# Down-projection schedule: sixteen seven-product quadruples per column pair, with the residual fetches moved to match

A Trainium2 kernel in raw Bass, reviewed for correctness before it was run.

## The reference

~~~python
import jax, jax.numpy as jnp
from jax import lax
import numpy as np
D_MODEL = 2048
BATCH = 1
SEQ = 256
DEPTH = 1
CHUNK = 64
EPS = 1e-6
ATTN_HEADS = 16
ATTN_KV_HEADS = 2
ATTN_HEAD_DIM = 64
ATTN_GROUP = ATTN_HEADS // ATTN_KV_HEADS
ATTN_WIDTH = ATTN_HEADS * ATTN_HEAD_DIM
ATTN_KV_WIDTH = ATTN_KV_HEADS * ATTN_HEAD_DIM
WINDOW = 128
WINDOW_CHUNKS = WINDOW // CHUNK
HG_WIDTH = D_MODEL - ATTN_WIDTH
HG_EXPAND = 128
HG_HEADS = HG_WIDTH // HG_EXPAND
HG_KEY_DIM = HG_EXPAND
HG_VAL_DIM = HG_WIDTH // HG_HEADS
HG_KEY_WIDTH = HG_HEADS * HG_KEY_DIM
D_MIX = ATTN_WIDTH + HG_WIDTH
D_FF = 5632
CONV_WIDTH = 3
SPLIT_SIZES = (ATTN_WIDTH, ATTN_KV_WIDTH, ATTN_KV_WIDTH, HG_KEY_WIDTH, HG_KEY_WIDTH, HG_WIDTH, HG_WIDTH)
SPLIT_POINTS = tuple(int(s) for s in np.cumsum(SPLIT_SIZES)[:-1])
D_IN_PROJ = int(sum(SPLIT_SIZES))
kernel_name = "hybrid_swa_hgrn2_convffn"
def rms_norm(x, gain):
    xf = x.astype(jnp.float32)
    y = xf * lax.rsqrt(jnp.mean(xf * xf, axis=-1, keepdims=True) + EPS)
    return (y * gain.astype(jnp.float32)).astype(x.dtype)
def alibi_slopes(n_heads):
    return jnp.asarray(np.array([2.0 ** (-8.0 * (h + 1) / n_heads) for h in range(n_heads)], dtype=np.float32))
def sliding_window_attention(q, k, v, q_gain, k_gain, sinks):
    B, S = q.shape[0], q.shape[1]
    nc = S // CHUNK
    qc = rms_norm(q.reshape(B, nc, CHUNK, ATTN_KV_HEADS, ATTN_GROUP, ATTN_HEAD_DIM), q_gain)
    kc = rms_norm(k.reshape(B, nc, CHUNK, ATTN_KV_HEADS, ATTN_HEAD_DIM), k_gain)
    vc = v.reshape(B, nc, CHUNK, ATTN_KV_HEADS, ATTN_HEAD_DIM)
    def band(t):
        tp = jnp.pad(t, ((0, 0), (WINDOW_CHUNKS - 1, 0), (0, 0), (0, 0), (0, 0)))
        return jnp.concatenate([tp[:, j:j + nc] for j in range(WINDOW_CHUNKS)], axis=2)
    kb, vb = band(kc), band(vc)
    scores = jnp.einsum('bnqhgd,bnkhd->bnhgqk', qc, kb).astype(jnp.float32) * (ATTN_HEAD_DIM ** -0.5)
    chunk_idx = jnp.arange(nc)
    q_pos = chunk_idx[:, None] * CHUNK + jnp.arange(CHUNK)[None, :]
    k_pos = (chunk_idx[:, None] - (WINDOW_CHUNKS - 1)) * CHUNK + jnp.arange(WINDOW)[None, :]
    dist = jnp.abs(q_pos[:, :, None] - k_pos[:, None, :]).astype(jnp.float32)
    valid = k_pos >= 0
    slopes = alibi_slopes(ATTN_HEADS).reshape(ATTN_KV_HEADS, ATTN_GROUP)
    scores = scores - slopes[None, None, :, :, None, None] * dist[None, :, None, None, :, :]
    scores = jnp.where(valid[None, :, None, None, None, :], scores, -1e30)
    sink = jnp.broadcast_to(sinks.astype(jnp.float32).reshape(1, 1, ATTN_KV_HEADS, ATTN_GROUP, 1, 1),
                            scores.shape[:-1] + (1,))
    probs = jax.nn.softmax(jnp.concatenate([scores, sink], axis=-1), axis=-1)[..., :-1]
    out = jnp.einsum('bnhgqk,bnkhd->bnqhgd', probs.astype(vb.dtype), vb)
    return out.reshape(B, S, ATTN_WIDTH)
def hgrn2(q, f, i, g, lower_bound, norm_gain):
    B, S = q.shape[0], q.shape[1]
    nc = S // CHUNK
    out_dtype = q.dtype
    qf = jax.nn.silu(q.astype(jnp.float32))
    forget = lower_bound + (1.0 - lower_bound) * jax.nn.sigmoid(f.astype(jnp.float32))
    kf = 1.0 - forget
    log_f = jnp.log(forget)
    def to_chunks(t, d):
        return t.reshape(B, nc, CHUNK, HG_HEADS, d).transpose(1, 0, 3, 2, 4)
    xs = (to_chunks(qf, HG_KEY_DIM), to_chunks(kf, HG_KEY_DIM),
          to_chunks(log_f, HG_KEY_DIM), to_chunks(i.astype(jnp.float32), HG_VAL_DIM))
    causal = jnp.tril(jnp.ones((CHUNK, CHUNK), dtype=bool))
    def step(state, inp):
        q_c, k_c, lf_c, v_c = inp
        b = jnp.cumsum(lf_c, axis=-2)
        rel = b[..., :, None, :] - b[..., None, :, :]
        decay = jnp.exp(jnp.where(causal[:, :, None], rel, -jnp.inf))
        scores = jnp.einsum('bhtd,bhsd,bhtsd->bhts', q_c, k_c, decay)
        intra = jnp.einsum('bhts,bhsv->bhtv', scores, v_c)
        inter = jnp.einsum('bhtd,bhdv->bhtv', q_c * jnp.exp(b), state)
        b_last = b[..., -1:, :]
        new_state = (jnp.exp(b_last)[..., 0, :, None] * state
                     + jnp.einsum('bhsd,bhsv->bhdv', k_c * jnp.exp(b_last - b), v_c))
        return new_state, intra + inter
    state0 = jnp.zeros((B, HG_HEADS, HG_KEY_DIM, HG_VAL_DIM), jnp.float32)
    _, ys = lax.scan(step, state0, xs)
    o = ys.transpose(1, 0, 3, 2, 4).reshape(B, S, HG_HEADS, HG_VAL_DIM)
    o = rms_norm(o, norm_gain)
    o = o * jax.nn.silu(g.astype(jnp.float32)).reshape(B, S, HG_HEADS, HG_VAL_DIM)
    return o.reshape(B, S, HG_WIDTH).astype(out_dtype)
def conv_ffn(h, w_up, conv_w, conv_b, w_down):
    S = h.shape[1]
    u = h @ w_up
    up = jnp.pad(u, ((0, 0), (CONV_WIDTH - 1, 0), (0, 0)))
    u = sum(conv_w[j] * up[:, j:j + S] for j in range(CONV_WIDTH)) + conv_b
    a, b = jnp.split(u, 2, axis=-1)
    return (jax.nn.silu(a) * b) @ w_down
def setup_inputs(seed: int = 0) -> dict:
    key = jax.random.key(seed)
    ks = jax.random.split(key, 16)
    nrm = jax.random.normal
    return {
        "x": nrm(ks[0], (BATCH, SEQ, D_MODEL), jnp.float32),
        "attn_norm": 1.0 + 0.02 * nrm(ks[1], (DEPTH, D_MODEL), jnp.float32),
        "w_in": nrm(ks[2], (DEPTH, D_MODEL, D_IN_PROJ), jnp.float32) * D_MODEL ** -0.5,
        "q_norm": 1.0 + 0.02 * nrm(ks[3], (DEPTH, ATTN_HEAD_DIM), jnp.float32),
        "k_norm": 1.0 + 0.02 * nrm(ks[4], (DEPTH, ATTN_HEAD_DIM), jnp.float32),
        "attn_sinks": 0.5 * nrm(ks[5], (DEPTH, ATTN_HEADS), jnp.float32),
        "hg_lb_logits": 0.5 * nrm(ks[6], (DEPTH + 1, HG_KEY_WIDTH), jnp.float32),
        "hg_norm": 1.0 + 0.02 * nrm(ks[7], (DEPTH, HG_VAL_DIM), jnp.float32),
        "w_out": nrm(ks[8], (DEPTH, D_MIX, D_MODEL), jnp.float32) * D_MIX ** -0.5,
        "ffn_norm": 1.0 + 0.02 * nrm(ks[9], (DEPTH, D_MODEL), jnp.float32),
        "w_ffn_up": nrm(ks[10], (DEPTH, D_MODEL, 2 * D_FF), jnp.float32) * D_MODEL ** -0.5,
        "ffn_conv_w": nrm(ks[11], (DEPTH, CONV_WIDTH, 2 * D_FF), jnp.float32) * CONV_WIDTH ** -0.5,
        "ffn_conv_b": 0.01 * nrm(ks[12], (DEPTH, 2 * D_FF), jnp.float32),
        "w_ffn_down": nrm(ks[13], (DEPTH, D_FF, D_MODEL), jnp.float32) * D_FF ** -0.5,
    }
def reference(x, attn_norm, w_in, q_norm, k_norm, attn_sinks, hg_lb_logits, hg_norm, w_out,
              ffn_norm, w_ffn_up, ffn_conv_w, ffn_conv_b, w_ffn_down):
    lower_bounds = jnp.cumsum(jax.nn.softmax(hg_lb_logits.astype(jnp.float32), axis=0), axis=0)
    for l in range(DEPTH):
        h = rms_norm(x, attn_norm[l])
        p = h @ w_in[l]
        aq, ak, av, hq, hf, hi, hg = jnp.split(p, SPLIT_POINTS, axis=-1)
        attn_out = sliding_window_attention(aq, ak, av, q_norm[l], k_norm[l], attn_sinks[l])
        hg_out = hgrn2(hq, hf, hi, hg, lower_bounds[l], hg_norm[l])
        mix = jnp.concatenate([attn_out, hg_out], axis=-1)
        x = x + mix @ w_out[l]
        h = rms_norm(x, ffn_norm[l])
        x = x + conv_ffn(h, w_ffn_up[l], ffn_conv_w[l], ffn_conv_b[l], w_ffn_down[l])
    return x
_drawn_inputs = setup_inputs
def setup_inputs(seed=0):
    import zlib
    import numpy as np
    out = dict(_drawn_inputs(seed))
    spreads = {}
    factors = {'attn_norm': 3.967,
     'q_norm': 8.0,
     'k_norm': 8.0,
     'attn_sinks': 8.0,
     'hg_norm': 6.236,
     'ffn_norm': 11.593,
     'ffn_conv_b': 24.499}
    for name, (base, spread) in spreads.items():
        noise = np.random.default_rng([zlib.crc32(name.encode()), seed]).standard_normal(out[name].shape)
        drawn = base * np.exp(spread * noise) if base else spread * noise
        out[name] = __import__('jax').numpy.asarray(drawn.astype(out[name].dtype))
    for name, factor in factors.items():
        out[name] = (out[name] * factor).astype(out[name].dtype)
    return out
~~~

## The kernel before

This version passed the check below.

Parts that the change does not touch are left out, as marked.

~~~python
import concourse.bass as bass
from concourse import mybir
from contextlib import ExitStack
F32 = mybir.dt.float32
F32R = mybir.dt.float32r
I32 = mybir.dt.int32
ACT = mybir.ActivationFunctionType
ALU = mybir.AluOpType
AX = mybir.AxisListType.X
P = 128
D_MODEL, SEQ, CHUNK = 2048, 256, 64
EPS = 1e-6
HEADS, KV_HEADS, HEAD_DIM = 16, 2, 64
HG_HEADS, HG_DIM = 8, 128
D_FF, CONV = 5632, 3
KT = D_MODEL // P
KT_FF = D_FF // P
TT = SEQ // P
RING = 4
HALF_UNIT = 512
FREE = 1
BANK_PAIRS = 2
GC = 256
GT = 512
Q_GROUPS = HEADS * HEAD_DIM // GC
PAIRS = HG_HEADS // 2
COL_Q, COL_KV = 0, HEADS * HEAD_DIM
COL_HQ = COL_KV + 2 * KV_HEADS * HEAD_DIM
COL_HF = COL_HQ + HG_HEADS * HG_DIM
COL_HI = COL_HF + HG_HEADS * HG_DIM
COL_HG = COL_HI + HG_HEADS * HG_DIM
BLOCK = 4
LEVELS = [4, 8, 16, 32, 64]
MASKED_LEVELS = LEVELS[:-1]
NARROW = 32
NL = len(LEVELS)
HALF = P // 2
UP_GROUPS = D_FF // GC
OUT_GROUPS = D_MODEL // GT
COLUMN_TILES = [slice(0, HALF), slice(HALF, P)]
NARROW_TILES = [slice(k, k + NARROW) for k in range(0, P, NARROW)]
CHUNKS = KT // 4
Q_F0 = 1 + Q_GROUPS
QUADS_OUT = KT // 8
Q_OUT = Q_F0 + 4 * PAIRS
Q_UP = Q_OUT + QUADS_OUT * OUT_GROUPS
Q_DOWN = Q_UP + 2 * UP_GROUPS
QUADRUPLES = KT_FF // 2
COLUMN_PAIRS = OUT_GROUPS // 2
PATTERNS = ["CCCCSSSSSDSSSSSDSSSSSc", "CcSSDSSSSSDSSSSSDSSSCc"]
KINDS = "".join(PATTERNS)
SEVENS = PATTERNS[0].count("S")
SEVEN_AT = [[at for at, kind in enumerate(pattern) if kind == "S"] for pattern in PATTERNS]
EIGHT_AT = [[at for at, kind in enumerate(pattern) if kind != "S"] for pattern in PATTERNS]
RESIDENT_SUMS = 14
PARKED_SUMS = SEVENS - RESIDENT_SUMS
LAST_PARKED_TURN = 6
FIRST_PARKED_TURN = LAST_PARKED_TURN - PARKED_SUMS + 1
SEVEN_ORDER = [*range(FIRST_PARKED_TURN), *range(RESIDENT_SUMS, SEVENS), *range(FIRST_PARKED_TURN, RESIDENT_SUMS)]
K_PAIR_AT = [[SEVEN_ORDER[SEVEN_AT[pair].index(at)] if at in SEVEN_AT[pair] else SEVENS + EIGHT_AT[pair].index(at)
              for at in range(QUADRUPLES)] for pair in range(COLUMN_PAIRS)]
ADDED_BEHIND = (23, "a")
MERGE_BEHIND = [(22, "a"), (43, "b")]
OLD_RING = 4
SLOTS = 4
SMALL_SLOT = SLOTS - 1
def slots_in_turn():
    slot_of, turn = [None] * OLD_RING, 0
    for kind in KINDS[OLD_RING:]:
        if kind in "CD":
            slot_of.append(SMALL_SLOT)
        else:
            slot_of.append(turn % SMALL_SLOT)
            turn += 1
    return slot_of
SLOT_OF = slots_in_turn()
HI_SLOTS = 2
SUM_STEP = (13, 3)
SCRATCH = 1024
G_OUT = 0
G_UP = G_OUT + OUT_GROUPS
G_DOWN = G_UP + 2 * UP_GROUPS
KEYS = 2 * P
PENALTIES = 12
FAR = -1e34
ROW = P * 4
EXP_MAX = 2.0 ** 62
FORGET_MIN = 2.0 ** -63
def hybrid_layer(nc, x, attn_norm, w_in, q_norm, k_norm, sinks, lb_logits, hg_norm, w_out,
                 ffn_norm, w_up, conv_w, conv_b, w_down, out):
    ctx = ExitStack()
    with ctx:
        def sb(name, shape, dt=F32):
            return ctx.enter_context(nc.sbuf_tensor(name, shape, dt))
        def sem(name):
            return ctx.enter_context(nc.semaphore(name))
        def align_next(name):
            start = nc.sbuf_base + -nc.sbuf_base % 32
            if start % ROW:
                sb(name, [P, (-start % ROW) // 4])
        align_next("ahead_of_tiles")
        more_start = nc.sbuf_base
        sb("more_sums", [P, 14 * 256])
        xt = sb("xt", [P, TT, D_MODEL])
        xt_region = [nc.sbuf_base - TT * D_MODEL * 4, nc.sbuf_base]
        hs = sb("hs", [P, KT, 2 * SEQ], F32R)
        hs_region = [nc.sbuf_base - KT * 2 * SEQ * 4, nc.sbuf_base]
        raw = sb("raw", [P, RING, 1024])
        w_hi = sb("w_hi", [P, RING, 1024], F32R)
        w_lo = sb("w_lo", [P, RING, 1024], F32R)
        consts_start = nc.sbuf_base
        neg_sink = sb("neg_sink", [P, HEADS])
        sink = sb("sink", [P, HEADS])
        eps = sb("eps", [P, 1])
        N_SMALL = 2 * HG_HEADS + 3 + 2 * KT
        N_CONV = 2 * D_FF // P
        cols = sb("cols", [P, N_SMALL + (1 + CONV) * N_CONV])
        lb = sb("lb", [P, HG_HEADS])
        one_lb = sb("one_lb", [P, HG_HEADS])
        lb_t = sb("lb_t", [P, 4, HG_HEADS])
        qk_gain = sb("qk_gain", [P, 1])
        q_eps = sb("q_eps", [P, TT])
        q_scale = sb("q_scale", [P, 2, TT, 2])
        ss = sb("ss", [P, TT])
        ss_part = sb("ss_part", [P, TT, OUT_GROUPS])
        x_rms_row = sb("x_rms_row", [P, SEQ])
        neg_ss = sb("neg_ss", [P, TT])
        o_ss = sb("o_ss", [P, TT * 2])
        partial_of_p7 = nc.alloc_sbuf_tensor_at("partial_of_p7", [P, GT], F32, offset=consts_start)[:, :]
        assert consts_start + GT * 4 <= nc.sbuf_base
        X_GAIN = [0, KT]
        LB = 2 * KT
        Q_GAIN = LB + 2 * HG_HEADS
        K_GAIN = Q_GAIN + 1
        HG_GAIN = Q_GAIN + 2
        C_BIAS = N_SMALL
        def conv_col(tap):
            return N_SMALL + (1 + tap) * N_CONV
        def region(name, size):
            align_next("ahead_of_" + name)
            sb(name, [P, size // 4])
            return [nc.sbuf_base - size, nc.sbuf_base]
        def sb_at(place, name, shape, dt=F32):
            size = 4
            for n in shape[1:]:
                size *= n
            start = place[0]
            place[0] += size
            place[0] += -place[0] % ROW
            assert place[0] <= place[1], name
            return nc.alloc_sbuf_tensor_at(name, shape, dt, offset=start)
        early = region("early_region", 18 * ROW)
        place = list(early)
        ident = sb_at(place, "ident", [P, P])
        head_mean = sb_at(place, "head_mean", [P, P])
        all_mean = sb_at(place, "all_mean", [P, P])
        rows = sb_at(place, "rows", [P, 1 + 1 + CONV, P])
        small = region("small_region", 8448)
        place = list(small)
        level_mask = sb_at(place, "level_mask", [P, NL - 1, TT, HALF])
        block_mask = sb_at(place, "block_mask", [P, TT, P])
        tile_start = sb_at(place, "tile_start", [P, 2 * SEQ])
        dist = sb_at(place, "dist", [P, KEYS])
        place = list(small)
        U = sb_at(place, "U", [P, 2, SEQ + 2])
        C = sb_at(place, "C", [P, 2, 2, SEQ])
        large = region("large_region", KT_FF * 2 * SEQ * 4)
        place = list(large)
        mix = sb_at(place, "mix", [P, KT, 2 * SEQ], F32R)
        FE = sb_at(place, "FE", [P, 2, SEQ])
        setup_place = list(place)
        QE = sb_at(place, "QE", [P, 2, SEQ])
        GE = sb_at(place, "GE", [P, TT, GC])
        OG = sb_at(place, "OG", [P, TT, 2, P])
        V = sb_at(place, "V", [P, TT, 2 * P])
        SG = sb_at(place, "SG", [P, 2 * SEQ])
        SQ = sb_at(place, "SQ", [P, 2 * SEQ])
        RS = sb_at(place, "RS", [P, 2 * SEQ])
        ST = sb_at(place, "ST", [P, 2, 3, P])
        shared = list(place)
        K = sb_at(place, "K", [P, 2, SEQ])
        LF = sb_at(place, "LF", [P, 2 * SEQ])
        B = sb_at(place, "B", [P, 2 * SEQ])
        XK = sb_at(place, "XK", [P, NL, 2 * SEQ])
        QB = sb_at(place, "QB", [P, 2 * SEQ])
        KB = sb_at(place, "KB", [P, 2 * SEQ])
        twice_centre = sb_at(place, "twice_centre", [P, 2 * SEQ // BLOCK])
        ahead_of_e = list(place)
        E = sb_at(place, "E", [P, NL + 1, 2, 2 * SEQ // 2])
        penalty = sb_at(ahead_of_e, "penalty", [P, PENALTIES, KEYS])
        place = list(setup_place)
        apart = sb_at(place, "apart", [P, KEYS])
        place = [large[0] + KT // 2 * 2 * SEQ * 4, large[0] + KT * 2 * SEQ * 4]
        kz = sb_at(place, "kz", [P, KV_HEADS * 2, SEQ])
        vt = sb_at(place, "vt", [P, 3, P])
        QN = sb_at(place, "QN", [P, 2, SEQ])
        PR = sb_at(place, "PR", [P, 4, KEYS])
        top = sb_at(place, "top", [P, 4, TT])
        place = list(setup_place)
        PT = sb_at(place, "PT", [P, 2, 2, 2, 2, P])
        exp_sink = sb("exp_sink", [P, 2, TT, 4])
        den = sb("den", [P, 2, TT, 4])
        place = list(shared)
        squares = sb_at(place, "squares", [P, TT, D_MODEL])
        place = list(large)
        gated = sb_at(place, "gated", [P, KT_FF, 2 * SEQ], F32R)
        place = list(early)
        s_tiles = [(sb_at(place, f"s_hi{n}", [P, 3, P], F32R), sb_at(place, f"s_lo{n}", [P, 3, P], F32R))
                   for n in range(3)]
        place = [more_start, xt_region[1]]
        s_tiles += [(sb_at(place, f"s_hi{n}", [P, 3, P], F32R), sb_at(place, f"s_lo{n}", [P, 3, P], F32R))
                    for n in range(3, RESIDENT_SUMS - 1)]
        s_tiles.append((sb("s_hi_top", [P, 3, P], F32R), sb("s_lo_top", [P, 3, P], F32R)))
        at_the_end = gated[:, KT_FF - 2:KT_FF, 0:3 * P]
        s_tiles += [[at_the_end[:, n, :].rearrange("p (c m) -> p c m", m=P) for n in range(2)]] * PARKED_SUMS
        parked_sums = sb_at(list(small), "parked_sums", [P, PARKED_SUMS, 2, 3, P], F32R)
        sums_in_dram = nc.dram_tensor("s_parked", (P, PARKED_SUMS * 2 * 3 * P), F32)
        sums_in_dram_v = sums_in_dram.ap().rearrange("p (s n m) -> p s n m", n=2, m=3 * P)
        x2 = sb_at(list(small), "x2", [P, TT, 2 * GT])
        def sb_blocks(name, first, n, dt=F32):
# ... lines 221 to 227 left out
        u_sums = nc.dram_tensor("u_sums", (SEVENS * 2 * P, 2 * GT), F32)
        u_sums_v = u_sums.ap().rearrange("(n j p) (c m) -> n j p c m", j=2, p=P, m=GT)
        parked = nc.dram_tensor("x2_parked", (SEQ, D_MODEL), F32)
        parked_v = parked.ap().rearrange("(t p) n -> p t n", p=P)
        bank = [ctx.enter_context(nc.psum_tensor(f"bank{i}", [P, 512], F32)) for i in range(8)]
        loaded = [sem(f"loaded{i}") for i in range(RING)]
        units_hi = sem("units_hi")
        units_split = sem("units_split")
        units_used = sem("units_used")
        groups_evacuated = sem("groups_evacuated")
        x_loaded = [sem(f"x_loaded{t}") for t in range(TT)]
        second_gains_loaded = sem("second_gains_loaded")
        gains_loaded, small_loaded, conv_loaded = sem("gains_loaded"), sem("small_loaded"), sem("conv_loaded")
        ident_made, banks_cleared, mean_cleared, all_mean_made = (
            sem("ident_made"), sem("banks_cleared"), sem("mean_cleared"), sem("all_mean_made"))
        pool_done, masks_made, cols_made, params_made = (
            sem("pool_done"), sem("masks_made"), sem("cols_made"), sem("params_made"))
        setup_step, mask_step, dist_made = sem("setup_step"), sem("mask_step"), sem("dist_made")
        param_step, param_exp = sem("param_step"), sem("param_exp")
        rows_transposed, xk_cleared = sem("rows_transposed"), sem("xk_cleared")
        w_in_taken = sem("w_in_taken")
        half_hi, half_split = sem("half_hi"), sem("half_split")
        penalties_made, q_eps_from = sem("penalties_made"), sem("q_eps_from")
        x_squared, x_summed, x_rms, x_rs, row_spread, row_made = (
            sem("x_squared"), sem("x_summed"), sem("x_rms"), sem("x_rs"),
            sem("row_spread"), sem("row_made"))
        x_transposed, h_hi, h_lo, u_summed = (
            sem("x_transposed"), sem("h_hi"), sem("h_lo"), sem("u_summed"))
        att_squared, att_mean, att_ln, att_rs, k_normed = (
            sem("att_squared"), sem("att_mean"), sem("att_ln"), sem("att_rs"), sem("k_normed"))
        kz_made, v_transposed, vt_made = (
            sem("kz_made"), sem("v_transposed"), sem("vt_made"))
        scores_made, biased, max_made, top_made = (
            sem("scores_made"), sem("biased"), sem("max_made"), sem("top_made"))
        exp_made, p_transposed, pt_made, pv_made = (
            sem("exp_made"), sem("p_transposed"), sem("pt_made"), sem("pv_made"))
        sink_made, den_summed, den_inverted, p_scaled = (
            sem("sink_made"), sem("den_summed"), sem("den_inverted"), sem("p_scaled"))
        att_hi, att_lo = sem("att_hi"), sem("att_lo")
        sg_clamped, sg_exp, sg_ln, sg_made = (
            sem("sg_clamped"), sem("sg_exp"), sem("sg_ln"), sem("sg_made"))
        forget_scaled, forget_made, log_made, k_made, sum_made = (
            sem("forget_scaled"), sem("forget_made"), sem("log_made"), sem("k_made"), sem("sum_made"))
        exponents_made, decays_made, silu_q, q_scaled, silu_g = (
            sem("exponents_made"), sem("decays_made"), sem("silu_q"), sem("q_scaled"), sem("silu_g"))
        centre_made = sem("centre_made")
        halves_copied, halves_added = sem("halves_copied"), sem("halves_added")
        v_made, levels_made, st_written, st_turn, st_made, negated = (
            sem("v_made"), sem("levels_made"), sem("st_written"), sem("st_turn"), sem("st_made"),
            sem("negated"))
        o_made, o_squared, o_ln, o_rs = sem("o_made"), sem("o_squared"), sem("o_ln"), sem("o_rs")
        o_gated, o_turned, hg_hi, hg_lo = sem("o_gated"), sem("o_turned"), sem("hg_hi"), sem("hg_lo")
        u_cleared, tap2, tap1, tap0 = sem("u_cleared"), sem("tap2"), sem("tap1"), sem("tap0")
        silu_a, ab_made, gated_hi, gated_lo = (
            sem("silu_a"), sem("ab_made"), sem("gated_hi"), sem("gated_lo"))
        summed_step, s_made, s_rounded, s_split = (
            sem("summed_step"), sem("s_made"), sem("s_rounded"), sem("s_split"))
        sum_parked, sums_back = sem("sum_parked"), sem("sums_back")
        x2_parked, x2_back = sem("x2_parked"), sem("x2_back")
        down_loaded = {piece: [sem(f"down_loaded_{piece}{n}") for n in range(SLOTS)] for piece in "ab"}
        four_loaded = {piece: [sem(f"four_loaded_{piece}{n}") for n in range(SMALL_SLOT)] for piece in "ab"}
        t2_made, t4_made = sem("t2_made"), sem("t4_made")
        sums_copied, sums_added = sem("sums_copied"), sem("sums_added")
        partial_copied, partial_step, q5_added, merged = (
            sem("partial_copied"), sem("partial_step"), sem("q5_added"), sem("merged"))
        banks_merged = sem("banks_merged")
        bank_done, out_added = sem("bank_done"), sem("out_added")
        stored = sem("stored")
        w_in_v = w_in.rearrange("(k p) n -> p k n", p=P)
        w_ig_v = w_in[:, COL_HI:COL_HG + HG_HEADS * HG_DIM].rearrange("(k p) (a n) -> p k a n", p=P, a=2)
        w_out_v = w_out.rearrange("(k p) n -> p k n", p=P)
        w_up_v = w_up.rearrange("(k p) n -> p k n", p=P)
        w_down_v = w_down.rearrange("(k p) n -> p k n", p=P)
        x_v = x.rearrange("(t p) n -> p t n", p=P)
        out_v = out.rearrange("(t p) n -> p t n", p=P)
        def pair_of(group):
            b = 2 * ((group + 1) % BANK_PAIRS)
            return bank[b], bank[b + 1]
        bank_x = [bank[4], bank[5], bank[6], bank[7], bank[1], bank[2], bank[3], bank[4]]
        X_BANKS = 7
        bank_rows = bank[5]
        bank_s, bank_p = bank[2:4], bank[4:6]
        low_banks, high_banks = [bank[0], bank[6]], [bank[1], bank[7]]
        banks_att = [high_banks if quad % 2 else low_banks for quad in range(Q_F0 + 1)]
        banks_o_att = [banks_att[3][0], banks_att[4][0], bank_s[0], bank_s[1]]
        bank_k_mean = bank[6]
        head_means = [banks_att[g + 1][1][:, 0:8].rearrange("p (a t b) -> p a t b", a=2, t=TT)
                      for g in range(Q_GROUPS)]
        banks_f = [None] + [low_banks if j % 2 else high_banks for j in range(1, PAIRS)]
        banks_q = [high_banks if j % 2 else low_banks for j in range(PAIRS)]
        bank_ig = [high_banks] + banks_f[1:]
        bank_scores = [bank[2:4], bank[4:6]]
        bank_o = bank[4]
        IG_QUADS = [Q_F0 + 4 * j + c for j in range(PAIRS) for c in (2, 3)]
        OF_I, OF_G = slice(0, GC), slice(GC, 2 * GC)
        CROSS, WITHIN = slice(P, 2 * P), 2 * P
        def loads_until(quad):
            if isinstance(quad, int):
                return quad + 1 + sum(q <= quad for q in IG_QUADS)
            return quad + 1 + len(IG_QUADS)
        def level_columns(l):
            return l // 4, (l % 4) * P
        def q_of(pair, at):
            return pair * QUADRUPLES + at
        def is_seven(pair, at):
            return PATTERNS[pair][at] == "S"
        def seven_of(pair, at):
            return pair * SEVENS + SEVEN_AT[pair].index(at)
        def pieces_of(q):
            return "abc" if is_seven(*divmod(q, QUADRUPLES)) else "ab"
        def piece_number(q, piece):
            return Q_DOWN * RING + sum(len(pieces_of(n)) for n in range(q)) + "abc".index(piece)
        def last_piece_in(q, piece, same_place, blocks):
            last = []
            for n in range(*blocks(q, piece).indices(7)):
                users = [piece_number(m, p) for m in range(OLD_RING, q) if same_place(m) for p in pieces_of(m)
                         if n in range(*blocks(m, p).indices(7))]
                if users:
                    last.append(users[-1])
            return max(last) if last else None
        def raw_piece_before(q, piece):
            return last_piece_in(q, piece, lambda m: SLOT_OF[m] == SLOT_OF[q], raw_blocks_of)
        def hi_piece_before(q, piece):
            return last_piece_in(q, piece, lambda m: m % HI_SLOTS == q % HI_SLOTS, blocks_of)
        LAST_OLD = piece_number(OLD_RING - 1, "b")
        def blocks_of(q, piece):
            if is_seven(*divmod(q, QUADRUPLES)):
                return {"a": slice(0, 2), "b": slice(2, 5), "c": slice(5, 7)}[piece]
            if KINDS[q] in "Dd":
                return {"a": slice(3, 5), "b": slice(5, 7)}[piece]
            return {"a": slice(0, 2), "b": slice(5, 7)}[piece]
        def raw_blocks_of(q, piece):
            if SLOT_OF[q] == SMALL_SLOT:
                return {"a": slice(0, 2), "b": slice(2, 4)}[piece]
            return blocks_of(q, piece)
        def slot_of(q, piece, as_lo):
            if SLOT_OF[q] == SMALL_SLOT:
                return slot3["ab".index(piece)][as_lo][:, :, :]
            return slots[SLOT_OF[q]][as_lo][:, blocks_of(q, piece), :]
        def raw_of(q, piece):
            return slot_of(q, piece, 0)
        def lo_slot(q, piece):
            return slot_of(q, piece, 1)
        def hi_slot(q, piece):
            return hi_slots[q % HI_SLOTS][:, blocks_of(q, piece), :]
        def in_large_slot(q):
            return KINDS[q] in "cd"
        def loaded_of(q, piece):
            return (four_loaded if in_large_slot(q) else down_loaded)[piece][SLOT_OF[q]]
        def down_loads(q):
            n = sum(is_seven(*divmod(m, QUADRUPLES)) + 1 for m in range(OLD_RING, q + 1)
                    if SLOT_OF[m] == SLOT_OF[q] and in_large_slot(m) == in_large_slot(q))
            return 16 * n
        def wait_for_down(engine, q, piece):
            engine.wait_ge(loaded_of(q, piece), down_loads(q))
        def wait_until_used(engine, number):
            engine.wait_ge(units_used, number + 1 + RING)
        sums_of = [[bank[4], bank[5], bank[6], bank[7]], [bank[0], bank[1], bank[2], bank[3]]]
        def bank_c(pair, t, b):
            return sums_of[pair][2 * t + b]
        def bank_p1(pair):
            return sums_of[1 - pair][0]
        def bank_q5(pair):
            return sums_of[1 - pair][1]
        def bank_p6(pair):
            return sums_of[1 - pair][2]
        def bank_p7(pair):
            return sums_of[1 - pair][3]
        def out_columns(pair, b):
            return slice((2 * pair + b) * GT, (2 * pair + b + 1) * GT)
        def out_both(pair):
            return slice(2 * pair * GT, 2 * (pair + 1) * GT)
        X2_PARTS = [(1, 1), (1, 0), (0, 0), (0, 1)]
        X2_PARTS_APART = 2 - (PARKED_SUMS - 1)
        SUMS_BACK_AT = [5, 7]
        X2_BACK_AT = [[5, 5, 17, 17], [13, 13, 19, 19]]
        FIRST_HALF, SECOND_HALF = slice(0, GT // 2), slice(GT // 2, GT)
        def last_half(pair):
            return bank_q5(pair)[:, FIRST_HALF]
        AS_MERGED = [(1, 0), (0, 0), (0, 1), (1, 1)]
        LAST_BANKS = [(b, t) for b in range(2) for t in range(TT)]
        def halves(ap, width):
            v = ap.rearrange("p (n two w) -> p n two w", two=2, w=width)
            return v[:, :, 0, :], v[:, :, 1, :]
        block = ctx.enter_context(nc.Block())
        @block.sync
        def _(sp):
            def load_unit(quad, i, view, row, rows_n, col, cols_n):
                sp.wait_ge(units_split, quad * RING + i + 1)
                sp.dma_start(raw[:, i, :].rearrange("p (k n) -> p k n", k=rows_n),
                             view[:, row:row + rows_n, bass.ds(col, cols_n)]).then_inc(loaded[i], 16)
            def load_channels(quad, view, col):
                for i in range(RING):
                    load_unit(quad, i, view, 4 * i, 4, col, GC)
            for t in range(TT):
                sp.dma_start(xt[:, t, :], x_v[:, t, :]).then_inc(x_loaded[t], 16)
            load_channels(0, w_in_v, COL_KV)
            sp.dma_start(rows[LB:LB + 2 * HG_HEADS, 0, :], lb_logits.rearrange("l (h c) -> (l h) c", c=P))\
                .then_inc(small_loaded, 16)
            for i in range(2):
                c = slice(i * HEAD_DIM, (i + 1) * HEAD_DIM)
                sp.dma_start(rows[Q_GAIN:Q_GAIN + 1, 0, c], q_norm).then_inc(small_loaded, 16)
                sp.dma_start(rows[K_GAIN:K_GAIN + 1, 0, c], k_norm).then_inc(small_loaded, 16)
            sp.dma_start(rows[HG_GAIN:HG_GAIN + 1, 0, :], hg_norm).then_inc(small_loaded, 16)
            sp.dma_start(rows[0:N_CONV, 1, :], conv_b.rearrange("a (r c) -> (a r) c", c=P))\
                .then_inc(conv_loaded, 16)
            for tap in range(CONV):
                sp.dma_start(rows[0:N_CONV, 2 + tap, :],
                             conv_w[tap:tap + 1, :].rearrange("a (r c) -> (a r) c", c=P))\
                    .then_inc(conv_loaded, 16)
            sp.dma_start(sink[:, :], sinks.broadcast_to([P, HEADS])).then_inc(conv_loaded, 16)
            with sp.Fori(0, Q_GROUPS) as g:
                load_channels(g + 1, w_in_v, g * GC + COL_Q)
            def load_i_and_g(quad, j):
                for u in range(2 * RING):
                    q, i = quad + u // RING, u % RING
                    sp.wait_ge(units_split, q * RING + i + 1)
                    for k in range(2):
                        sp.dma_start(raw[:, i, k * GT:(k + 1) * GT].rearrange("p (a n) -> p a n", a=2),
                                     w_ig_v[:, 2 * u + k, :, bass.ds(j * GC, GC)]).then_inc(loaded[i], 16)
            load_channels(Q_F0, w_in_v, COL_HF)
            load_channels(Q_F0 + 1, w_in_v, COL_HQ)
            with sp.Fori(0, PAIRS - 1) as j:
                load_i_and_g(j * 4 + Q_F0 + 2, j)
                load_channels(j * 4 + Q_F0 + 4, w_in_v, j * GC + COL_HF + GC)
                load_channels(j * 4 + Q_F0 + 5, w_in_v, j * GC + COL_HQ + GC)
            load_i_and_g(Q_OUT - 2, PAIRS - 1)
            with sp.Fori(0, OUT_GROUPS) as n:
                for c in range(QUADS_OUT):
                    for i in range(RING):
                        load_unit(n * QUADS_OUT + Q_OUT + c, i, w_out_v, 8 * c + 2 * i, 2, n * GT, GT)
            with sp.Fori(0, UP_GROUPS) as g:
                load_channels(g * 2 + Q_UP, w_up_v, g * GC)
                load_channels(g * 2 + Q_UP + 1, w_up_v, g * GC + D_FF)
            def fetch_sums(pair):
                if pair == 0:
                    sp.wait_ge(gated_lo, UP_GROUPS)
                    sp.wait_ge(sum_parked, 16 * PARKED_SUMS)
                else:
                    sp.wait_ge(stored, 16)
                sp.dma_start(parked_sums[:, :, :, :, :].rearrange("p s n c m -> p (s n c m)").bitcast(F32),
                             sums_in_dram.ap()).then_inc(sums_back, 16)
            def fetch_x2(pair, part):
                if part == 0 and pair == 0:
                    sp.wait_ge(x2_parked, 16 * OUT_GROUPS)
                t, b = X2_PARTS[part]
                if part == X2_PARTS_APART:
                    wait_until_used(sp, piece_number(q_of(pair, SEVEN_AT[pair][LAST_PARKED_TURN]), "c"))
                sp.dma_start(x2[:, t, b * GT:(b + 1) * GT], parked_v[:, t, out_columns(pair, b)]).then_inc(x2_back, 16)
            def load_old(q):
                for r, piece in enumerate("ab"):
                    unit = piece_number(q, piece)
                    sp.wait_ge(units_split, unit + 1)
                    sp.dma_start(raw[:, unit % RING, :], w_down_v[:, 2 * K_PAIR_AT[0][q] + r, out_both(0)])\
                        .then_inc(loaded[unit % RING], 16)
            def wait_for_slot(q, piece):
                before = raw_piece_before(q, piece)
                if before is not None:
                    wait_until_used(sp, before)
                elif SLOT_OF[q] == 2:
                    wait_until_used(sp, LAST_OLD - 3 if piece == "a" else LAST_OLD - 1)
                elif SLOT_OF[q] == SMALL_SLOT and piece == "b":
                    wait_until_used(sp, LAST_OLD)
            def load_seven(pair, at):
                q, n = q_of(pair, at), K_PAIR_AT[pair][at]
                a_loaded, b_loaded = loaded_of(q, "a"), loaded_of(q, "b")
                wait_for_slot(q, "a")
                sp.dma_start(raw_of(q, "a")[:, 0, :], w_down_v[:, 2 * n, out_columns(pair, 1)]).then_inc(a_loaded, 16)
                sp.dma_start(raw_of(q, "a")[:, 1, :], u_sums_v[n, 1, :, pair, :]).then_inc(a_loaded, 16)
                wait_for_slot(q, "b")
                sp.dma_start(raw_of(q, "b")[:, 0:2, :].rearrange("p b m -> p (b m)"),
                             w_down_v[:, 2 * n + 1, out_both(pair)]).then_inc(b_loaded, 16)
                sp.dma_start(raw_of(q, "b")[:, 2, :], u_sums_v[n, 0, :, pair, :]).then_inc(b_loaded, 16)
            def load_four(pair, at):
                q = q_of(pair, at)
                for r, piece in enumerate("ab"):
                    wait_for_slot(q, piece)
                    sp.dma_start(raw_of(q, piece).rearrange("p b m -> p (b m)"),
                                 w_down_v[:, 2 * K_PAIR_AT[pair][at] + r, out_both(pair)])\
                        .then_inc(loaded_of(q, piece), 16)
            for q in range(OLD_RING):
                load_old(q)
            wait_until_used(sp, Q_DOWN * RING - 1)
            sp.wait_ge(sums_added, 16 * 2 * SEVENS)
            for pair in range(COLUMN_PAIRS):
                for at in range(QUADRUPLES):
                    if q_of(pair, at) < OLD_RING:
                        continue
                    if is_seven(pair, at):
                        load_seven(pair, at)
                    else:
                        load_four(pair, at)
                    if at == SUMS_BACK_AT[pair]:
                        fetch_sums(pair)
                    for part in range(len(X2_PARTS)):
                        if at == X2_BACK_AT[pair][part]:
                            fetch_x2(pair, part)
        @block.gpsimd
        def _(pool):
            pool.sem_inc(units_split, RING)
            pool.sem_inc(units_used, RING)
            pool.sem_inc(groups_evacuated, BANK_PAIRS)
            for s in (st_made, ab_made):
                pool.sem_inc(s, FREE)
            pool.memset(ident[:, :], 0.0).then_inc(setup_step, 1)
            pool.wait_ge(setup_step, 1)
            pool.affine_select(out=ident[:, :], in_=ident[:, :], compare_op=ALU.not_equal, fill=1.0,
                               base=0, pattern=[[-1, P]], channel_multiplier=1).then_inc(ident_made, 1)
            pool.memset(eps[:, :], EPS)
            pool.memset(level_mask[:, :, :, :], 1.0).then_inc(setup_step, 1)
            pool.memset(block_mask[:, :, :], 1.0).then_inc(setup_step, 1)
            pool.memset(tile_start[:, :], 1.0).then_inc(setup_step, 1)
            apart_int = apart[:, :].bitcast(I32)
            pool.iota(apart_int[:, 0:P], [[-1, P]], base=0, channel_multiplier=1).then_inc(pool_done, 1)
            def keep_where_positive(ap, base, pattern, channel_multiplier):
                return pool.affine_select(out=ap, in_=ap, compare_op=ALU.is_ge, fill=0.0, base=base,
                                          pattern=pattern, channel_multiplier=channel_multiplier)
            pool.wait_ge(setup_step, 4)
            pool.memset(tile_start[:, :].rearrange("p (n w) -> p n w", w=P)[:, :, 0:1], 0.0)
            for l, w in enumerate(MASKED_LEVELS):
                keep_where_positive(level_mask[:, l, :, :].rearrange("p t (n w) -> p t n w", w=w), 0,
                                    [[0, TT], [-2 * w, HALF // w], [0, w]], 1).then_inc(mask_step, 1)
            keep_where_positive(block_mask[:, :, :].rearrange("p t (n w) -> p t n w", w=BLOCK), 0,
                                [[0, TT], [-BLOCK, P // BLOCK], [0, BLOCK]], 1).then_inc(mask_step, 1)
            pool.wait_ge(mask_step, len(MASKED_LEVELS) + 1)
            for l, w in enumerate(MASKED_LEVELS):
                keep_where_positive(level_mask[:, l, :, :].rearrange("p t (n w) -> p t n w", w=w), w - 1,
                                    [[0, TT], [2 * w, HALF // w], [0, w]], -1).then_inc(mask_step, 1)
            keep_where_positive(block_mask[:, :, :].rearrange("p t (n w) -> p t n w", w=BLOCK), 0,
                                [[0, TT], [BLOCK, P // BLOCK], [1, BLOCK]], -1).then_inc(mask_step, 1)
            pool.wait_ge(mask_step, 2 * (len(MASKED_LEVELS) + 1))
            pool.memset(ST[:, :, :, :], 0.0).then_inc(masks_made, 1)
            def make_penalty(n):
                pool.tensor_scalar(penalty[:, n % PENALTIES, :], dist[:, :], 2.0 ** (-8.0 * (n + 1) / HEADS), None,
                                   ALU.mult).then_inc(penalties_made, 1)
            pool.wait_ge(dist_made, 4)
            for n in range(PENALTIES):
                make_penalty(n)
            pool.wait_ge(x_squared, 2 * TT)
            pool.memset(XK[:, :, :], 0.0).then_inc(xk_cleared, 1)
            for n in range(PENALTIES, HEADS):
                pool.wait_ge(biased, n - PENALTIES + 1)
                make_penalty(n)
            def wait_for_step(step):
                pool.wait_ge(units_used, (Q_F0 + 3) * RING + step * SUM_STEP[0] // SUM_STEP[1] + RING)
            def column_block(tile, c):
# ... lines 574 to 1874 left out
_INS = ["x", "attn_norm", "w_in", "q_norm", "k_norm", "attn_sinks", "hg_lb_logits", "hg_norm", "w_out",
        "ffn_norm", "w_ffn_up", "ffn_conv_w", "ffn_conv_b", "w_ffn_down"]
_LAYER = {"w_in", "w_out", "w_ffn_up", "ffn_conv_w", "w_ffn_down"}
def kernel(**inputs):
# ... lines 1879 to 1884 left out
    for name in _INS:
# ... lines 1886 to 1889 left out
        args.append(nc.dram_tensor(f"in_{name}_dram", a.shape, _mybir.dt.from_np(a.dtype),
                                   kind="ExternalInput").ap())
    out = nc.dram_tensor("out_dram", (SEQ, D_MODEL), _mybir.dt.float32, kind="ExternalOutput").ap()
# ... lines 1893 to 1896 left out
~~~

## The change

The down projection handles K-tile pairs either with seven block products (kind `S`) or with eight (kinds `C`, `D`, `c`). The change raises the seven-product quadruples from 15 to 16 of 22 in each column pair, saving one block product per pair. The sixteenth activation sum has no resident tile, so two sums now go through DRAM and return to the small region. The fetches of the parked residual `x2` are rescheduled because the returned sums now occupy more of the memory they share.

~~~diff
--- before.py
+++ after.py
@@ -46,9 +46,9 @@
 Q_UP = Q_OUT + QUADS_OUT * OUT_GROUPS
 Q_DOWN = Q_UP + 2 * UP_GROUPS
 QUADRUPLES = KT_FF // 2
 COLUMN_PAIRS = OUT_GROUPS // 2
-PATTERNS = ["CCCCSSSSSDSSSSSDSSSSSc", "CcSSDSSSSSDSSSSSDSSSCc"]
+PATTERNS = ["CCCCSSSSSSSDSSSSSSSSSc", "CcSSDSSSSSSSDSSSSSSSDc"]
 KINDS = "".join(PATTERNS)
 SEVENS = PATTERNS[0].count("S")
 SEVEN_AT = [[at for at, kind in enumerate(pattern) if kind == "S"] for pattern in PATTERNS]
 EIGHT_AT = [[at for at, kind in enumerate(pattern) if kind != "S"] for pattern in PATTERNS]
@@ -399,9 +399,9 @@
             return slice(2 * pair * GT, 2 * (pair + 1) * GT)
         X2_PARTS = [(1, 1), (1, 0), (0, 0), (0, 1)]
         X2_PARTS_APART = 2 - (PARKED_SUMS - 1)
         SUMS_BACK_AT = [5, 7]
-        X2_BACK_AT = [[5, 5, 17, 17], [13, 13, 19, 19]]
+        X2_BACK_AT = [[5, 16, 16, 18], [15, 15, 19, 19]]
         FIRST_HALF, SECOND_HALF = slice(0, GT // 2), slice(GT // 2, GT)
         def last_half(pair):
             return bank_q5(pair)[:, FIRST_HALF]
         AS_MERGED = [(1, 0), (0, 0), (0, 1), (1, 1)]
~~~

## The check

The check is the build for the chip, then a run in the instruction-level simulator with its race detector on. The run must end, and the outputs must be finite and agree with the reference within bounds. The ways it can end:

A. it passes
B. a data race: two accesses to the same memory (SBUF, PSUM or DRAM) that nothing orders, a PSUM bank conflict among them
C. a semaphore race: a wait that different increments can meet, or an increment or clear that is not ordered with a wait and can change what the wait sees
D. deadlock or hang: instructions wait on each other for ever, whether the build finds the cycle, the simulator stops, or the run times out
E. NaN or inf turns up in an output or on the way
F. wrong values: finite, but they differ from the reference by more than the check allows
G. a read of memory that was never written or still holds another tile's data, or an access out of bounds
H. the build refuses the kernel: no space, an operand or instruction that the hardware rules do not allow, or a check of the builder such as low-precision accumulation
I. the chip stops the program with an error

## The review, before the run

**Patterns and derived indices.** Both strings still have 22 letters.
- Pair 0 is 4 C, 7 S, D, 9 S, c. Pair 1 is C, c, 2 S, D, 7 S, D, 7 S, D, c. Each has 16 `S`, so the single `SEVENS` taken from `PATTERNS[0]` holds for both.
- `PARKED_SUMS` becomes 2 and `FIRST_PARKED_TURN` 5. `SEVEN_ORDER` is 0..4, 14, 15, 5..13, a permutation of 16.
- Eights take K pairs 16..21. The old ring (`q < 4`) uses 16..19, and K pair 21 stays last in both pairs.

**Space.** `parked_sums` grows to 2·2·3·128·4 = 6144 bytes, within the 8448-byte small region. `s_tiles` has 14 resident entries plus two parked ones, so indices reach 15. `u_sums` scales with `SEVENS`.

**`parked_sums` against `x2`.** Both start at the region's base.
- The sums cover bytes 0..6143. `x2` part (1,1) covers 6144..8191, (1,0) 4096..6143, (0,0) 0..2047 and (0,1) 2048..4095.
- Only the first entry of `X2_PARTS` is disjoint. `X2_PARTS_APART = 2 - (PARKED_SUMS - 1)` gives 1, so the wait precedes the first overlapping part. Later parts follow in SP order.
- The wait names turn 6: `at` 10 in pair 0, `at` 9 in pair 1. Those parts are fetched at 16 and 15, when the named pieces are already loaded, so the wait can be met.

**Fetching the sums.** Turns 5 and 6 fall at `at` 9 and 10, then 8 and 9. `SUMS_BACK_AT = [5, 7]` precedes both. Pair 0 waits for `gated_lo` 22, which covers the old `U` and `C` bytes, and for `sum_parked` 32. Pair 1 waits for `stored` 16. That must cover the whole pair-0 store, since `x2` (1,1) was already refilled behind this wait alone. The pair-0 merge and add follow `q` 22 and 23, loaded before SP reaches that wait.

**Slots and load counts.** Large slots run 0,1,2,0,1,2,0 for `q` 4..10 and continue in turn, with `D` in slot 3.
- `down_loads` counts two DMAs per piece of a seven and one per piece of a four, matching `load_seven` and `load_four`.
- After a `c`, `raw_piece_before` works per block. For `q` 25 in slot 1, piece `b` looks back to 18's `b`, and piece `a` to 21's `a`.
- The first use of slot 2 is still `q` 6. Slot 3 is first used at `q` 11, later than before.
- At `q` 42, `D` replaces `C`; its hi blocks 3:7 are covered by `hi_piece_before`.
- Pieces `(22, "a")`, `(23, "a")` and `(43, "b")` keep their kinds. The last `S` stays at 20 and 19.

**Staging of parked sums.** Both parked entries of `s_tiles` name the same bytes, the end of `gated`. With one parked sum, no second sum reused them. Sum 15 must now wait for sum 14's parking DMA, and K pair 21 must wait for both. The Trainium skill, "DMA: Bandwidth & Descriptors", says that only the full completion count shows a DMA is done. The makers of these sums are not shown. The surrounding code is parametric in `PARKED_SUMS`, which suggests the wait exists.

**Weight sums: the place deserving least trust.** `wait_for_step` waits for `32 + step*13//3 + 4` on `units_used`, and `SUM_STEP` did not change.
- SP loads nothing past `q` 3 until `sums_added` reaches 16·32. Until then `units_used` can reach at most 4 + 292 + 8 = 304.
- With about two steps per seven, the last threshold is near 32 + 134 + 4 = 170, which is harmless.
- With four steps per seven, step 63 needs 32 + 273 + 4 = 309, which deadlocks. The old 60 steps would have ended at 291.
- The step loop is not shown. A copy paired with its add in one step, two sums per seven, fits the 2·`SEVENS` count better.

**Numerics.** One more seven-product pair adds little rounding error to split float32r products.

Every suspicion in the visible code is closed. Two rest on unseen code.

A 0.61, B 0.09, C 0.03, D 0.17, E 0.01, F 0.05, G 0.02, H 0.02, I 0.00

Forecast: A

## The result

The version deadlocked.

~~~text
DeadlockException: Deadlock detected!
simulate(): machine quiescent with 43 timeline(s) still parked — deadlock:
  core 0 I-1060: parked on SemWait { wait: SyncWait { sync_type: semaphore, id: 106, ant_name: Some("units_used"), wait_mode: sem_ge_imm, wait_value: Some(309), wait_reg: None }, receive_overhead_ns: 8 }
  core 0 I-2748: parked on SemWait { wait: SyncWait { sync_type: semaphore, id: 213, ant_name: Some("down_loaded_a0"), wait_mode: sem_ge_imm, wait_value: Some(32), wait_reg: None }, receive_overhead_ns: 4 }
  core 0 I-5257: parked on SemWait { wait: SyncWait { sync_type: semaphore, id: 104, ant_name: Some("units_hi"), wait_mode: sem_ge_imm, wait_value: Some(301), wait_reg: None }, receive_overhead_ns: 7 }
  core 0 I-5259: parked on DeviceAcquire { device: Engine { engine: DVE, component: WAIT_STAGE }, role: OTHER, parts: DeviceParts { mask: 65535, mode: 0 } }
  core 0 I-5261: parked on DeviceAcquire { device: Engine { engine: DVE, component: WAIT_STAGE }, role: OTHER, parts: DeviceParts { mask: 65535, mode: 0 } }
  core 0 I-5263: parked on DeviceAcquire { device: Engine { engine: DVE, component: WAIT_STAGE }, role: OTHER, parts: DeviceParts { mask: 65535, mode: 0 } }
  core 0 I-611: parked on SemWait { wait: SyncWait { sync_type: semaphore, id: 230, ant_name: Some("sums_added"), wait_mode: sem_ge_imm, wait_value: Some(512), wait_reg: None }, receive_overhead_ns: 0 }
  core 0 I-8645: parked on DeviceAcquire { device: Engine { engine: PE, component: WAIT_STAGE }, role: OTHER, parts: DeviceParts { mask: 65535, mode: 0 } }
  core 0 I-8645: parked on SemWait { wait: SyncWait { sync_type: semaphore, id: 105, ant_name: Some("units_split"), wait_mode: sem_ge_imm, wait_value: Some(305), wait_reg: None }, receive_overhead_ns: 29 }
  core 0 I-8646: parked on DeviceAcquire { device: Engine { engine: PE, component: WAIT_STAGE }, role: OTHER, parts: DeviceParts { mask: 65535, mode: 0 } }
  core 0 I-8647: parked on DeviceAcquire { device: Engine { engine: PE, component: WAIT_STAGE }, role: OTHER, parts: DeviceParts { mask: 65535, mode: 0 } }
  core 0 I-8648: parked on DeviceAcquire { device: Engine { engine: PE, component: WAIT_STAGE }, role: OTHER, parts: DeviceParts { mask: 65535, mode: 0 } }
  core 0 I-8649: parked on DeviceAcquire { device: Engine { engine: PE, component: WAIT_STAGE }, role: OTHER, parts: DeviceParts { mask: 65535, mode: 0 } }
  core 0 I-8650: parked on DeviceAcquire { device: Engine { engine: PE, component: WAIT_STAGE }, role: OTHER, parts: DeviceParts { mask: 65535, mode: 0 } }
[cut]
~~~

## The repair

A later version passed the same check. Against the failing version:

~~~diff
--- before.py
+++ after.py
@@ -69,19 +69,19 @@
     for kind in KINDS[OLD_RING:]:
         if kind in "CD":
             slot_of.append(SMALL_SLOT)
         else:
             slot_of.append(turn % SMALL_SLOT)
             turn += 1
     return slot_of
 SLOT_OF = slots_in_turn()
 HI_SLOTS = 2
-SUM_STEP = (13, 3)
+SUM_STEP = (4, 1)
 SCRATCH = 1024
 G_OUT = 0
 G_UP = G_OUT + OUT_GROUPS
 G_DOWN = G_UP + 2 * UP_GROUPS
 KEYS = 2 * P
 PENALTIES = 12
 FAR = -1e34
 ROW = P * 4
 EXP_MAX = 2.0 ** 62
@@ -394,19 +394,19 @@
         def bank_p7(pair):
             return sums_of[1 - pair][3]
         def out_columns(pair, b):
             return slice((2 * pair + b) * GT, (2 * pair + b + 1) * GT)
         def out_both(pair):
             return slice(2 * pair * GT, 2 * (pair + 1) * GT)
         X2_PARTS = [(1, 1), (1, 0), (0, 0), (0, 1)]
         X2_PARTS_APART = 2 - (PARKED_SUMS - 1)
         SUMS_BACK_AT = [5, 7]
-        X2_BACK_AT = [[5, 16, 16, 18], [15, 15, 19, 19]]
+        X2_BACK_AT = [[5, 14, 14, 14], [7, 15, 15, 15]]
         FIRST_HALF, SECOND_HALF = slice(0, GT // 2), slice(GT // 2, GT)
         def last_half(pair):
             return bank_q5(pair)[:, FIRST_HALF]
         AS_MERGED = [(1, 0), (0, 0), (0, 1), (1, 1)]
         LAST_BANKS = [(b, t) for b in range(2) for t in range(TT)]
         def halves(ap, width):
             v = ap.rearrange("p (n two w) -> p n two w", two=2, w=width)
             return v[:, :, 0, :], v[:, :, 1, :]
         block = ctx.enter_context(nc.Block())
~~~

## Which parts matter

Each of these was run through the same check:

- only the part of the repair at lines 78 to 78 (from `SUM_STEP = (13, 3)`) of the failing version: passed the check
- only the part of the repair at lines 403 to 403 (from `X2_BACK_AT = [[5, 16, 16, 18], [15, 15, 19, 19]]`) of the failing version: deadlocked, as before

## Why

**The fault.** The pattern change raised `SEVENS` from 15 to 16 and left `SUM_STEP = (13, 3)` alone. `wait_for_step` turns the step number into a threshold on `units_used`:

`(Q_F0 + 3) * RING + step * SUM_STEP[0] // SUM_STEP[1] + RING`

`Q_F0` is 5, so this is 36 + step·13//3. The tool shows a wait on `units_used` for 309, which is 36 + 273. Only step 63 gives 273, since 63·13 = 819. Step 63 is the last of 64 steps if there are four per seven-product quadruple, which is the natural reading. With 15 sevens the last step would be 59, with threshold 291.

**How far `units_used` can go.** In SP's code order, `load_old` loads quadruples 0 to 3. Then come `wait_until_used(sp, Q_DOWN * RING - 1)` and `sp.wait_ge(sums_added, 16 * 2 * SEVENS)`. Only after these are quadruples 4 and later loaded.

`Q_DOWN * RING` is 73·4 = 292, and the old ring adds eight pieces, numbers 292 to 299. With the initial `pool.sem_inc(units_used, RING)` the semaphore can reach 4 + 300 = 304. Meeting 309 needs piece 304 used, which is piece `b` of quadruple 5, an `S` that SP loads behind the `sums_added` wait.

**The cycle.** In Pool's code, whose loop is not shown, the step wait is taken to stand before the work of that step. In SP's code the `sums_added` wait stands before the load of quadruple 4.
- Pool waits for 309, which needs pieces that only SP can load.
- SP is parked on `sums_added` at 512 = 16·2·16, whose last increments depend on Pool's remaining step.

The other lines are consequences. `down_loaded_a0` at 32 is the first load of quadruple 4, piece `a`, which counts two DMAs. `units_hi` 301 and `units_split` 305 both belong to piece 300, that same piece.

**The repair.** `SUM_STEP = (4, 1)` makes step 63 wait for 36 + 252 = 288. That is below 304 and below the 296 reached when every piece before the down projection has been used. The wait no longer needs anything behind SP's gate, so the cycle is gone. This line alone passed the check, race detector included, so it cures the fault.

The new `X2_BACK_AT` has nothing to do with it. Alone it deadlocked as before, and the failing version's table passed once `SUM_STEP` was changed.

**Not settled.** The loop that calls `wait_for_step`, and the lines that raise `sums_added` and, after the initial `pool.sem_inc(units_used, RING)`, `units_used`, lie in the left-out part. Four steps per seven and the link from step 63 to `sums_added` are inferred from 309 and 512. Why the steps are paced by `units_used` is not shown.

## On a chip

The fault would hang a chip too: the two waits form a cycle whatever the timing, because `units_used` cannot pass 304 until SP passes a wait that needs Pool to pass 309. This rests on the code's arithmetic, the tool's parked waits and the inferred link from step 63 to `sums_added`. The Trainium skill, "Debugging Trainium Hangs", names an unsatisfiable set of semaphore waits as a cause of hangs; no chip run is shown.

## The review in hindsight

The review found the place, called it the one deserving least trust, and worked out both numbers: "step 63 needs 32 + 273 + 4 = 309, which deadlocks", against a ceiling of 304. It then chose A and gave D 0.17.

The step that went wrong is "A copy paired with its add in one step, two sums per seven, fits the 2·`SEVENS` count better". That assumed 32 steps from the number of `sums_added` increments, which, by their factor of 16, appear to count DMAs and not steps. The loop was left out, so its length could not be read.

The printed constants did favour the other reading. At four steps per seven the passing version's 60 steps end at 291, just under the 296 reached when the up projection's pieces are used. At two per seven its 30 steps would end at 36 + 125 = 161, with more than half of that stretch unused. A slope as odd as 13/3 looks fitted to the first case. The review had 291 in hand and did not ask why it fell so close to that end.

The closing "Every suspicion in the visible code is closed" also sits badly with a constant that had not followed `SEVENS`, though the next sentence left two suspicions to unseen code.

## What to carry to other kernels

When a change raises a count, look for pacing constants that multiply the step number and did not change with it. Compute the last step's threshold and compare it with the highest value the semaphore can reach before the producer's own gate. If the step count is hidden, find which count makes the old constant fit its window closely. A small margin in the passing version is a warning that one more item may exceed it.
